# A change to a kernel

A Trainium2 kernel in raw Bass. Each change is traced through the code before it is run; then its result is given, and at the end why.

## The inputs

From the reference program:

~~~python
D_MODEL = 1024
BATCH = 1
SEQ = 512
DEPTH = 1
CHUNK = 64
HEAD_DIM = 64
RWKV_HEADS = 8
D_RWKV = RWKV_HEADS * HEAD_DIM
DECAY_LORA = 64
ICLR_LORA = 64
DECAY_SCALE = 0.606531
GN_EPS = 64e-5
ATT_HEADS = 8
D_ATT = ATT_HEADS * HEAD_DIM
IDX_HEADS = 8
IDX_DIM = 64
TOPK_MAX = 256
Q_BLOCK = 128
NORM_EPS = 1e-6
N_RWKV_COLS = 3 * D_RWKV + DECAY_LORA + ICLR_LORA + D_RWKV
N_DSA_COLS = 3 * D_ATT + D_ATT + IDX_HEADS * IDX_DIM + IDX_DIM + IDX_HEADS
N_MERGE_COLS = 2 * D_MODEL
N_IN = N_RWKV_COLS + N_DSA_COLS + N_MERGE_COLS
RWKV_SPLITS = (D_RWKV, 2 * D_RWKV, 3 * D_RWKV, 3 * D_RWKV + DECAY_LORA,
               3 * D_RWKV + DECAY_LORA + ICLR_LORA)
DSA_SPLITS = (D_ATT, 2 * D_ATT, 3 * D_ATT, 4 * D_ATT,
              4 * D_ATT + IDX_HEADS * IDX_DIM,
              4 * D_ATT + IDX_HEADS * IDX_DIM + IDX_DIM)
_first_inputs = first_inputs
_narrow_inputs = first_inputs
GRID_W = 64
CTX_LEN = 256
D_MIX = D_MODEL
CONV_CH = D_MIX // 2
CONV_WIDTH = 31
def setup_inputs(seed=0):
    out = dict(first_inputs(seed))
    for name, value in second_inputs(seed + 1).items():
        if name != "x":
            out[name + "_2"] = value
    for name, value in third_inputs(seed + 2).items():
        if name != "x":
            out[name + "_3"] = value
    return out
def setup_inputs(seed=0):
    import zlib
    import numpy as np
    out = dict(_drawn_inputs(seed))
    spreads = {}
    factors = {'q_gain': 5.89,
     'k_gain': 7.6,
     'b_mod_2': 2.92,
     'norm_mix_g_2': 8.0,
     'conv_b_2': 7.84,
     'conv_ln_g_2': 8.0,
     'conv_ln_b_2': 8.0,
     'rpb_2': 8.0,
     'norm_ffn_g_2': 6.184}
    for name, (base, spread) in spreads.items():
        noise = np.random.default_rng([zlib.crc32(name.encode()), seed]).standard_normal(out[name].shape)
        drawn = base * np.exp(spread * noise) if base else spread * noise
        out[name] = jnp.asarray(drawn.astype(out[name].dtype))
    for name, factor in factors.items():
        out[name] = (out[name] * factor).astype(out[name].dtype)
    return out
~~~

## The kernel

This version passes the check below. Parts that the changes do not touch are left out, as marked.

~~~python
from contextlib import ExitStack, nullcontext
import numpy as np
import concourse.bass as bass
from concourse import mybir
F32 = mybir.dt.float32
ALU = mybir.AluOpType
ACT = mybir.ActivationFunctionType
AXX = mybir.AxisListType.X
MUL, ADD, SUB, MAX, MIN = ALU.mult, ALU.add, ALU.subtract, ALU.max, ALU.min
P = 128
T = 512
D = 1024
KD = D // P
TB = T // P
L = 256
HD = 64
BIG = 1e30
BANKS = 8
# ... lines 19 to 22 left out
EVEN_SUMMED = (1, 2, 3, 4, 5, 6, 7, 11, 12, 13, 14)
ODD_SUMMED = [0, 1, 2, 3, 4] + [6 * G - 1 + i for G in range(1, 4) for i in (0, 1, 2, 4, 5)]
SLOT = 4096
DECAY = 0.606531
E_ = 16
CAP = 64
FE = 2048
class Counter:
    def __init__(self, sem):
        self.sem, self.total, self.base = sem, 0, 0
# ... lines 33 to 35 left out
    def at(self, n):
        return self.base + n
class Line:
    def __init__(self, eng, own):
        self.eng, self.own, self.last = eng, own, None
    def __call__(self, ins, sig=None, step=1):
        sig = sig or self.own
# ... lines 43 to 46 left out
    def after(self, sig, n):
        self.eng.wait_ge(sig.sem, sig.at(n))
# ... lines 49 to 74 left out
def mask_arrays():
    i = np.arange(P)
    row, col = i[:, None], i[None, :]
# ... lines 78 to 85 left out
    row, col = i[:, None] % 64, np.arange(64)[None, :]
    c16 = row // 16 == col // 16
    half = {"L16": (row > col) & c16, "L": row > col, "U16": (row < col) & c16, "Uoff": (row < col) & ~c16,
            "I": row == col, "quarter": row % 32 == col}
    return np.concatenate([m[k].astype(np.float32) for k in MASKS] + [half[k].astype(np.float32) for k in HALF_MASKS], 1)
class Chip:
    def __init__(self, nc, ctx, arrays, plan):
        self.nc, self.ctx, self.A, self.plan = nc, ctx, arrays, plan
        def sb(name, shape, dt=F32):
            return ctx.enter_context(nc.sbuf_tensor(name, shape, dt))
        self.xT = sb("xT", [P, KD, T])
# ... lines 97 to 101 left out
        self.msk = sb("masks", [P, len(MASKS) * P + len(HALF_MASKS) * 64])
# ... lines 103 to 105 left out
        self.mod2 = sb("mod2", [P, 48, 2])
        self.sm = sb("small", [P, 192])
        self.eps = sb("eps", [P, 5])
        self.ps = ctx.enter_context(nc.psum_tensor("ps", [P, BANKS, 512], F32))
        self.S = {}
# ... lines 111 to 113 left out
        more = [self.slot(10, 2), self.hT[:, :, :], self.slot(8, 2), self.slot(6, 2), self.slot(2, 2)]
# ... lines 115 to 122 left out
        for i, slot in enumerate(START_SLOTS):
# ... lines 124 to 126 left out
        summed = [own - 4, own - 3, own, own + 1, out, out + 1] + [last + i for i in EVEN_SUMMED] + [last + 15 + i for i in ODD_SUMMED]
# ... lines 128 to 135 left out
        for sem, n in self.ends:
# ... lines 137 to 140 left out
    def counter(self, name):
        if name not in self.S:
            self.S[name] = Counter(self.ctx.enter_context(self.nc.semaphore(name)))
        return self.S[name].rebase()
    def counters(self, *names):
        return [self.counter(n) for n in names]
    def v(self, name, i=0, n=None):
        a, w = AT[name]
        return self.vec[:, a + i:a + i + (n or 1)]
    def m(self, name):
        i = MASKS.index(name)
        return self.msk[:, i * P:(i + 1) * P]
# ... lines 153 to 157 left out
    def slot(self, i, n=1, kt=None):
        a = self.W[:, i:i + n, :].rearrange("p s n -> p (s n)")
        return a.rearrange("p (k t) -> p k t", t=T)
# ... lines 161 to 192 left out
    def weight_parts(self, i):
        w = self.block_view(i)
        j = self.sum_order[i]
        rooms = self.w_rooms
# ... lines 197 to 199 left out
    def activation_parts(self, source=None):
# ... lines 201 to 224 left out
    def part(v, dve):
        (a11, a12, a21, a22), (s1, s2, s3, s4) = ch.weight_parts(i)
        if n == 0:
            ch.block_wait(dve, i)
        out, x, y, op = ((s1, a21, a22, ADD), (s2, s1, a11, SUB), (s3, a11, a21, SUB), (s4, a12, s2, SUB))[n]
        v(dve.tensor_tensor(out, x, y, op), ch.S["weight_sums"])
# ... lines 231 to 233 left out
def activation_sum(ch, n, source=None):
    def part(v, dve):
        (b11, b12, b21, b22), (t1, t2, t3, t4) = ch.activation_parts(source)
        out, x, y = ((t1, b12, b11), (t2, b22, t1), (t3, b22, b12), (t4, t2, b21))[n]
        v(dve.tensor_tensor(out, x, y, SUB), ch.S["h_sums"])
    return part
def activation_sums(ch, source=None):
# ... lines 241 to 243 left out
def seven_tiles(ch, tiles, b, natural, dst, before=None, plain_first=False):
    by_act = ch.S["tile_scalar_done"]
    copied = sum(t[5][0] is not None for t in tiles) + 1
    d11, d12, d21, d22 = dst
# ... lines 248 to 254 left out
        def part(v, dve, ps, sig):
            if after_copy:
                v.after(by_act, copied)
            for out, x, op in steps:
                got = ps.rearrange("p (m t) -> p m t", m=2)
                v(dve.tensor_tensor(out, x, got, op), sig if out is steps[-1][0] else None)
        return part
    evictions = {1: (first, None), 6: (None, add((d12, d11, ADD), after_copy=True)), 7: (None, add((d21, d12, ADD))),
                 5: (None, add((d22, d21, ADD), (d12, d12, ADD))), 3: (None, add((d12, d12, ADD))),
                 4: (None, add((d21, d21, SUB))), 2: (None, add((d11, d11, ADD)))}
    if plain_first:
# ... lines 266 to 272 stand in the diff
    def taken(ps):
# ... lines 274 to 288 stand in the diff
        into(v, dve, d12, taken(ps), low, sig)
    def summed(op, out, gain):
        def part(v, dve, ps, sig):
            v(dve.tensor_tensor(u, u, taken(ps), op))
            into(v, dve, out, u, gain, sig)
# ... lines 294 to 305 stand in the diff
            a.after(vector_done, done)
            for square in parts:
                square(a, act)
        return part
    beside.add(5, scalar=squares(6, norm.square(0), norm.square(1)), vector=None)
    beside.add(6, scalar=squares(7, norm.square(2), norm.square(3)), vector=norm.gather(1))
# ... lines 312 to 318 stand in the diff
    return x[:, 0:2, 0:L], x[:, 0:2, L:T], x[:, 2:4, 0:L], x[:, 2:4, L:T]
def product_operands(ch, i, p, source):
    (a11, a12, a21, a22), (s1, s2, s3, s4) = ch.weight_parts(i)
    (b11, b12, b21, b22), (t1, t2, t3, t4) = ch.activation_parts(source)
    return {1: (a11, b11, 0, 0), 2: (a12, b21, 0, 0), 3: (s4, b22, 4, 0), 4: (a22, t4, 0, 4), 5: (s1, t1, 1, 1),
            6: (s2, t2, 2, 2), 7: (s3, t3, 3, 3)}[p]
def project(ch, nblocks, tiles, ahead=None, extra_sync=None, vector_first=None, vector_after=None, scalar_after=None,
            banks=BANKS, tensor_beside={}, vector_beside={}, scalar_beside={}, norm=None, normed_from=0, order=None, split=None,
# ... lines 327 to 329 left out
    R = banks
    order = order or list(range(R))
# ... lines 332 to 490 left out
    ch.used = first + nblocks
# ... lines 492 to 497 left out
    dst, bias, first = band
    n = dst.shape[2]
    def part(v, dve, ps, sig):
        v(dve.tensor_tensor(dst, ps.rearrange("p (g r) -> p g r", r=32)[:, :, first:first + n],
                            bias.unsqueeze(2).to_broadcast([P, 4, n]), ADD), sig)
# ... lines 503 to 524 left out
    dst, bias, first = band
    n = dst.shape[2]
    def part(a, act, ps, sig):
        for g in range(4):
            a(act.activation(dst[:, g, :], ps[:, 32 * g + first:32 * g + first + n], ACT.Identity, bias=bias[:, g:g + 1]),
              sig if g == 3 else None)
# ... lines 531 to 536 left out
    a(act.activation(out, src, ACT.Ln, bias=eps, scale=scale))
    a(act.activation(out, out, ACT.Exp, scale=-0.5), done)
# ... lines 539 to 542 left out
class Norm:
    def __init__(self, ch, src, dst, ntok, gain, shift, bank, sq, room, tag="", order=None, banded=False):
        self.order, self.banded = order or list(range(src.shape[1])), banded
        self.ch, self.src, self.dst, self.n, self.gain, self.bias = ch, src, dst, ntok, gain, shift
        self.kt, self.bank = src.shape[1], ch.ps[:, bank, 0:ntok]
        self.sq, self.rstd, self.tmp = sq[:, :, 0:ntok], room[:, 0, 0:ntok], room[:, 1:3, 0:ntok]
        self.squares, self.gathered, self.sums, self.rooted, self.scaled, self.shifted = ch.counters(
            *[tag + n for n in ("norm_squares", "norm_gathered", "norm_sums", "norm_root", "norm_scaled", "norm_shifted")])
    def room(self, k):
        return self.sq[:, 0 if k == 0 else 1 + (k - 1) % 3, :]
    def square(self, k):
        def part(a, act):
            if k >= 4:
                a.after(self.gathered, k - 3)
            a(act.square(self.room(k), self.src[:, self.order[k], :]), self.squares)
        return part
    def gather(self, k):
        def part(v, dve):
            v.after(self.squares, k + 1)
            v(dve.tensor_tensor(self.room(0), self.room(0), self.room(k), ADD), self.gathered)
        return part
    def sum(self, pe):
        pe.wait_ge(self.gathered.sem, self.gathered.at(self.kt - 2))
        pe.matmul(self.bank, self.ch.m("ones"), self.room(0), start=True, stop=False)
        pe.wait_ge(self.squares.sem, self.squares.at(self.kt))
        pe.matmul(self.bank, self.ch.m("ones"), self.room(self.kt - 1), start=False, stop=True).then_inc(self.sums.sem, 1)
        self.sums.total += 1
    def square_quarter(self, i):
        n, cols = self.order[6], slice(i * L, (i + 1) * L)
        def part(a, act):
            a(act.square(self.tmp[:, i, :].rearrange("p (m t) -> p m t", m=2), self.src[:, n:n + 2, cols]), self.squares)
        return part
    def sum_six(self, pe):
        pe.wait_ge(self.gathered.sem, self.gathered.at(5))
        pe.matmul(self.bank, self.ch.m("ones"), self.room(0), start=True, stop=False, skip_group_check=True)
    def sum_quarter(self, pe, i):
        pe.wait_ge(self.squares.sem, self.squares.at(7 + i))
        for m in range(2):
            ins = pe.matmul(self.bank[:, i * L:(i + 1) * L], self.ch.m("ones"), self.tmp[:, i, m * L:(m + 1) * L],
                            start=False, stop=m == 1, skip_group_check=True)
        return ins
    def sum_quarters(self, pe):
        self.sum_six(pe)
        self.sum_quarter(pe, 0)
        self.sum_quarter(pe, 1).then_inc(self.sums.sem, 1)
# ... lines 588 to 590 left out
    def root(self, a, act):
# ... lines 592 to 600 left out
    def scale(self, v, dve):
# ... lines 602 to 610 left out
class ChainedNorm:
    def __init__(self, ch, gain, gain2, sq, order):
        self.ch, self.order, self.kt, self.sq = ch, order, KD, sq
        self.src, self.dst, self.g, self.g2 = ch.xT, ch.hT, gain, gain2
        self.sum_bank, self.turn_bank, self.both_rooms, self.first_room = (ch.ps[:, i, :] for i in (0, 1, 6, 7))
        self.columns, self.both = ch.sm[:, 0:16].rearrange("p (k c) -> p k c", c=2), ch.sm[:, 16:24]
        self.r1, self.t, self.r2, self.half = (ch.sm[:, 168 + 4 * i:172 + 4 * i] for i in range(4))
        self.rows = sq[0:2, 0, :]
# ... lines 619 to 628 left out
    def square(self, k):
        def part(a, act):
            if k >= 4:
                a.after(self.sums, k - 3)
            a(act.square(self.sq[:, k % 4, :], self.src[:, self.order[k], :]), self.squares)
        return part
    def sum(self, k):
        def part(pe):
            pe.wait_ge(self.squares.sem, self.squares.at(k + 1))
            if k == 0:
                pe.wait_ge(self.columns_ready.sem, self.columns_ready.at(1))
            pe.matmul(self.sum_bank[0:2, :], self.columns[:, self.order[k], :], self.sq[:, k % 4, :], start=k == 0,
                      stop=k == KD - 1).then_inc(self.sums.sem, 1)
# ... lines 642 to 655 left out
    def root(self, a, act):
        a.after(self.turned, 1)
        a(act.activation(self.r1, self.turned_sums(0), ACT.Sqrt, bias=self.ch.eps[:, 0:1], scale=1.0 / D), self.rooted)
        a.after(self.second, 1)
        a(act.activation(self.r2, self.t, ACT.Sqrt, bias=self.ch.eps[:, 0:1]), self.second_root)
# ... lines 661 to 678 left out
    def spread(self, pe):
        pe.wait_ge(self.inverted.sem, self.inverted.at(1))
        for room, r in ((self.both_rooms, self.r2), (self.first_room, self.r1)):
# ... lines 682 to 686 left out
    def scale(self, v, dve):
# ... lines 688 to 693 left out
        def part(v, dve):
            v.after(self.spread_out, 2)
            v(dve.scalar_tensor_tensor(self.src[:, k, :], self.src[:, k, :], self.g[:, k:k + 1], self.first_room, MUL, MUL))
# ... lines 697 to 699 left out
def seq(*parts):
    def run(*engine):
        for part in parts:
            part(*engine)
    return run
class Beside:
    def __init__(self):
        self.tensor, self.scalar, self.vector = {}, {}, {}
    def add(self, where, tensor=None, scalar=None, vector=None):
        place = int(np.floor(where))
        for parts, key, part in ((self.tensor, where, tensor), (self.scalar, place, scalar),
                                 (self.vector, place, vector)):
            if part:
                parts[key] = seq(parts[key], part) if key in parts else part
    def project(self, ch, nblocks, tiles, **options):
        project(ch, nblocks, tiles, tensor_beside=self.tensor, scalar_beside=self.scalar,
                vector_beside=self.vector, **options)
def beside_stream(norm, n0=0):
    vector_done = norm.ch.S["tile_vector_done"]
    def square(k):
        def part(a, act):
            a.after(vector_done, n0 + k + 1)
            norm.square(k)(a, act)
        return part
# ... lines 724 to 727 left out
def both(one, other):
    return {n: seq(*[parts[n] for parts in (one, other) if n in parts]) for n in {*one, *other}}
ADA_ORDER = [1024, 0, 1536, 512]
def block1_start(ch, block):
    nc, A, ps = ch.nc, ch.A, ch.ps
    got_vec, got_masks, got_rest = ch.counters("vectors_loaded", "masks_loaded", "other_masks_loaded")
    got_x = ch.counters(*[f"x_loaded{i}" for i in range(4)])
    zeroed, conditions, squares, gathered, sums, rooted, rows, staged, turned, ready = ch.counters(
        "conditions_zeroed", "conditions_ready", "norm_squares", "norm_gathered", "norm_sums", "norm_root", "ada_rows",
        "rows_staged", "rows_turned", "h_ready")
    sq, rstd = ch.slot(4, 2), ch.slot(6)[:, 0, :]
    ada = (0, 1, 4, 5)
    for n, b in enumerate(ada):
        ch.free_at[b] = (rows.sem, rows.at(n + 1))
# ... lines 742 to 767 left out
    def _(pe):
        pe.wait_ge(got_masks.sem, got_masks.at(16))
        pe.wait_ge(gathered.sem, gathered.at(KD - 2))
        pe.matmul(ps[:, 7, :], ch.m("ones"), sq[:, 0, :], start=True, stop=False)
        pe.wait_ge(squares.sem, squares.at(KD))
        pe.matmul(ps[:, 7, :], ch.m("ones"), sq[:, KD - 1, :], start=False, stop=True).then_inc(sums.sem, 1)
# ... lines 774 to 858 left out
    at = [woven.index(t) for group in groups for t in group]
    beside = Beside()
# ... lines 861 to 863 left out
        beside.project(ch, 16, woven, banks=4, ahead=1, extra_sync=load, joined=block, early=early)
def rwkv_prepare(ch, beside, k_at, r_at, g_at):
    ps = ch.ps
# ... lines 867 to 869 left out
    before, cum, inverse = ch.slot(8), ch.slot(5), ch.slot(10)
    aux = ch.counter("aux_loaded")
    (sq_ready, th_ready, products, lora_out, roots, cum_ready, exps, cml_ready, bonus_in) = ch.counters(
        "key_square_ready", "tanh_ready", "chunk_products", "lora_read", "roots_ready", "cum_ready",
        "exps_done", "cml_ready", "bonus_in_ready")
    by_dve = ch.S["tile_vector_done"]
# ... lines 876 to 899 left out
    def bonus_sums(pe):
        for j in range(4):
            pe.wait_ge(roots.sem, roots.at(j + 1))
# ... lines 903 to 908 left out
        def part(a, act):
            for j in (first, first + 1):
                for i, (out, bias) in enumerate(((before, "w0"), (key, "a0"))):
                    a.after(products, 2 * j + i + 1)
                    a(act.activation(out[:, j, :], ps[:, 4 + 2 * (j - first) + i, :], ACT.Sigmoid, bias=ch.v(bias, j)),
                      lora_out)
# ... lines 915 to 919 left out
        a(act.activation(kka, kka, ACT.Exp, scale=-0.5), roots)
    def exponents(a, act):
        a.after(cml_ready, 1)
        a(act.activation(inverse, cum, ACT.Exp, scale=-1.0), exps)
# ... lines 924 to 971 left out
    nc, ps = ch.nc, ch.ps
# ... lines 973 to 975 left out
    order = [0, 2, 1, 3, 4, 6, 5, 7]
    place = {h: q for q, h in enumerate(order)}
    room = ch.ring.rearrange("p r n -> p (r n)").rearrange("p (i n) -> p i n", n=2048)
# ... lines 979 to 990 left out
    plain = [("copy", D2, XD, D_), ("copy", XD2, D_, XD), ("copy", D_, XD2, D2), ("both", None, D2, None),
             ("add", INV, D_, INV), ("copy", D2, XD, D_), ("add", INV, D2, INV), ("copy", XD2, INV, "I"),
             ("copy", D2, XO, XD2), ("add", D_, D2, INV), ("add", D_, D2, D_), ("add", D_, D2, D_),
             ("copy", XD, LK, D_), ("w2", None, XD, "v")]
# ... lines 995 to 1113 left out
                v(dve.tensor_tensor(group(INV, g), group(XD, g), wide(ch.half_mask("I")), ADD), evacuated)
# ... lines 1115 to 1142 left out
    nc, ps = ch.nc, ch.ps
# ... lines 1144 to 1199 left out
    beside = Beside()
# ... lines 1201 to 1206 left out
    tiles = [(0, "N", s * P, ch.hT, T, copy_to(v_keys[:, s, :])) for s in range(4)]
    beside.project(ch, 1, tiles, banks=2, ahead=4)
def rwkv_output(ch):
    nc, ps = ch.nc, ch.ps
# ... lines 1211 to 1215 left out
    cen, sq = ch.slot(0), [ch.rpiece(9 + i) for i in range(4)]
    q, k = ch.slot(9), ch.slot(10)
    grams, masked, y_sum, y_out, sums, cen_out, sq_out, roots = ch.counters(
        "grams", "grams_masked", "y_sum", "y_out", "y_means", "y_centred", "y_squares", "y_roots")
# ... lines 1220 to 1258 left out
        def part(pe):
            pe.wait_ge(y_out.sem, y_out.at(j + 1))
            pe.wait_ge(masked.sem, masked.at(16))
            pe.matmul(ps[:, B0 + j, :], ch.m("blk64"), yT[:, j, :], start=True, stop=True).then_inc(sums.sem, 1)
            sums.total += 1
        return part
    def square_mean(j):
        def part(pe):
            pe.wait_ge(sq_out.sem, sq_out.at(j + 1))
            pe.matmul(ps[:, B0 + j, :], ch.m("blk64"), sq[j], start=True, stop=True).then_inc(sums.sem, 1)
            sums.total += 1
# ... lines 1270 to 1291 left out
        def part(a, act):
            a.after(y_sum, j + 1)
            a(act.copy(yT[:, j, :], ps[:, B0 + 4 + j % 2, :]), y_out)
        return part
    def square(a, act):
        for j in range(4):
            a.after(cen_out, j + 1)
            a(act.square(sq[j], cen[:, j, :]), sq_out)
# ... lines 1300 to 1306 left out
    beside = Beside()
# ... lines 1308 to 1315 left out
    tiles = [(3 * b, "T", j * P, ch.hT, T, copy_to(dst[:, j, :])) for b, dst in ((0, q), (1, k)) for j in range(4)]
    beside.project(ch, 4, tiles, banks=2, ahead=1)
def head_norm(ch, beside, places, tiles, mask, width, bank, sq, rt, eps_col=0):
    ps = ch.ps
    squares, sums, roots, normed = ch.counters("hn_squares", "hn_sums", "hn_roots", "hn_normed")
    def square(i):
        def part(a, act):
            if i >= 4:
                a.after(sums, i - 3)
            a(act.square(sq[:, i % 4, :], tiles[i][0]), squares)
        return part
    def total(i):
        def part(pe):
            pe.wait_ge(squares.sem, squares.at(i + 1))
            if i >= 2:
                pe.wait_ge(roots.sem, roots.at(i - 1))
            pe.matmul(ps[:, bank + i % 2, :], ch.m(mask), sq[:, i % 4, :], start=True, stop=True).then_inc(sums.sem, 1)
# ... lines 1333 to 1343 left out
        def part(v, dve):
            x, gain = tiles[i]
            v.after(roots, i + 1)
            v(dve.reciprocal(rt[:, i % 4, :], rt[:, i % 4, :]))
            v(dve.scalar_tensor_tensor(x, x, gain, rt[:, i % 4, :], MUL, MUL), normed)
# ... lines 1349 to 1354 left out
class Attention:
    def __init__(self, ch, units, scale, bank, width, room, sinks=False):
        self.ch, self.units, self.scale, self.sinks = ch, units, scale, sinks
# ... lines 1358 to 1360 left out
        self.bank = bank
        wide = room.rearrange("p k t -> p (k t)")
        self.S = [wide[:, i * 768:(i + 1) * 768] for i in range(3)]
# ... lines 1364 to 1392 left out
    def tensor(self, i):
        def part(pe):
# ... lines 1395 to 1407 left out
            if 3 <= i < self.N + 3:
                u, gi = self.units[i - 3], self.group[i - 3]
                pe.wait_ge(self.copied.sem, self.copied.at(i - 2))
                if gi >= 2:
                    pe.wait_ge(self.taken.sem, self.taken.at(gi - 1))
# ... lines 1413 to 1416 left out
                ins.then_inc(self.summed.sem, 1)
# ... lines 1418 to 1436 left out
                    v(dve.tensor_reduce(stat[:, 0:1], s[:, 0:u["cols"]], AXX, MAX))
# ... lines 1438 to 1481 left out
class PairAttention:
# ... lines 1483 to 1524 left out
    def values(self, pe, i, part=0, parts=1):
        if 0 <= i < self.N:
            u, g = self.pairs[i], self.group[i]
            if part == 0:
                pe.wait_ge(self.copied.sem, self.copied.at(2 * i + 2))
                if g >= 2:
                    pe.wait_ge(self.taken.sem, self.taken.at(g - 1))
# ... lines 1532 to 1537 left out
            if part == parts - 1:
                ins.then_inc(self.summed.sem, 1)
                self.summed.total += 1
    def tensor(self, i):
        j = i - self.lag
        parts = 2 if self.lag > 2 and i + 1 >= self.N else 1
# ... lines 1544 to 1599 left out
    def spread(self, beside, places):
# ... lines 1601 to 1634 left out
def dsa_scores(ch):
# ... lines 1636 to 1656 left out
    def row(s):
# ... lines 1658 to 1670 left out
def dsa_select(ch):
    score, bias = ch.slot(8), ch.slot(7)
    best = ch.sm[:, 152:160]
    def run(v, dve):
        v(dve.tensor_copy(bias[:, 0, 0:P], ch.m("adm")))
        for s in range(1, 4):
            n = P * (s + 1)
            row = score[:, s, 0:n]
# ... lines 1679 to 1684 left out
def dsa_attention(ch, tiles):
    q, k, v, gate, bias, out = (ch.slot(9), ch.slot(10), ch.slot(4), ch.slot(3), ch.slot(7), ch.slot(11))
    pairs, both = [], (slice(0, 64), slice(64, 128))
# ... lines 1688 to 1722 left out
            def part(v, dve, ps, sig, n=4 * b + j):
                v(dve.tensor_tensor(merged[:, n, :], ps, ga[:, n, :], MUL), sig)
# ... lines 1725 to 1743 left out
            def part(v, dve, ps, sig, n=4 * b + j):
                v.after(opened, 4 * (n // 4) + 4)
                v(dve.tensor_tensor(tmp[:, n % 4, :], ps, gb[:, n, :], MUL), sig)
                v(dve.tensor_tensor(merged[:, n, :], merged[:, n, :], tmp[:, n % 4, :], ADD))
# ... lines 1748 to 1787 left out
    def part(v, dve):
        for o, j, c, g in ((24, 8, 0, "norm_mix_g_2"), (32, 8, 1, "norm_mix_g_2"), (40, 32, 0, "norm_ffn_g_2")):
            v(dve.scalar_tensor_tensor(ch.sm[:, o:o + 8], ch.mod2[:, j:j + 8, c], 1.0, ch.v(g, 0, 8), ADD, MUL))
# ... lines 1791 to 1802 left out
def conv_norm(ch, y, sq, room, bank):
    ps = ch.ps
    mean, rstd = room[:, 0, :], room[:, 1, :]
    sums, centred, squares, root, made = ch.counters("cn_sums", "cn_centred", "cn_squares", "cn_root", "cn_made")
# ... lines 1807 to 1813 left out
    def square_total(pe):
        for j in range(4):
            pe.wait_ge(squares.sem, squares.at(j + 1))
# ... lines 1817 to 1824 left out
    def scale(v, dve):
# ... lines 1826 to 1828 left out
    def square(a, act):
        for j in range(4):
            a.after(centred, j + 1)
            a(act.square(sq[:, j, :], y[:, j, :]), squares)
# ... lines 1833 to 1835 left out
    def finish(a, act):
        for j in range(4):
            a.after(centred, 5 + j)
            a(act.activation(y[:, j, :], sq[:, j, :], ACT.Silu, bias=ch.v("conv_ln_b_2", j),
                             scale=ch.v("conv_ln_g_2", j)), made)
# ... lines 1841 to 1845 left out
    def part(line, dve):
        line.after(norm.shifted, KD)
        for i in (10, 9):
            line(dve.memset(ch.slot(i).rearrange("p (n a) t -> p n (a t)", n=2)[:, :, 768:1024], 0.0))
    return part
def scale_table(ch, h):
    def part(line, dve):
        line.after(ch.S["bias_loaded"], 16 * (h + 1))
        t = bias_tables(ch)[h % 4][:, 0:768].rearrange("p (c r) -> p c r", r=8)
        outside = ch.m("win")[:, 0:96].unsqueeze(2).to_broadcast([P, 96, 8])
        line(dve.scalar_tensor_tensor(t, t, HD ** 0.5, outside, MUL, ADD))
    return part
def neighbourhood_attention(ch, block, finish_convolution):
# ... lines 1859 to 1870 left out
    pairs, both = [], (slice(0, 64), slice(64, 128))
# ... lines 1872 to 1896 left out
        def part(a, act):
            a.after(multiplied, s + 1)
            a(act.copy(v[4 + s], ch.ps[:, 7 - s, :]), there)
# ... lines 1900 to 1916 left out
def block2_mixer(ch, norm):
# ... lines 1918 to 1925 left out
    def load_tables(sp):
        norm.wait(sp, KD - 1)
# ... lines 1928 to 1953 left out
    (total, square_total), (square, take_root, finish), (centre, scale) = conv_norm(ch, y, ch.slot(5), ch.slot(6), 7)
    vector_beside = {5 + 2 * j: conv_taps(ch, vpad, y, j) for j in range(4)}
    project(ch, 5, tiles, banks=7, vector_first=clear_ends,
            vector_after=seq(clear_context_bias(ch, norm), scale_table(ch, 0), scale_table(ch, 1), centre, scale), norm=norm,
            normed_from=4, ahead=2, extra_sync=load_tables, tensor_beside={20: total, 22: square_total},
# ... lines 1959 to 1967 stand in the diff
        sp.dma_start(wr, ch.A["w_router_2"].rearrange("(k p) e -> p k e", p=P)).then_inc(aux.sem, 16)
        aux.total += 16
    def weigh(v, dve):
        v(dve.memset(weighted, 0.0))
        v.after(aux, 16)
        for k in range(KD):
            shift = ch.mod2[:, 24 + k, 0:1]
# ... lines 1975 to 1978 left out
                v(dve.scalar_tensor_tensor(constant, wr[:, k, :], shift, constant, MUL, ADD))
    ch.keep_parts(ch.slot(0, 2).rearrange("p k t -> p (k t)"), [ch.W[:, 6, :], ch.W[:, 9, :]])
    ch.counter("h_sums")
# ... lines 1982 to 1988 stand in the diff
    for n in range(4):
        beside.add(1 + n, vector=weight_sum(ch, out + 1, n))
    def gain_pairs(v, dve):
        v(dve.tensor_copy(ch.sm[:, 48:56], ch.mod2[:, 24:32, 0]))
    beside.add(5, vector=seq(weigh, gain_pairs))
# ... lines 1994 to 1998 left out
def router_views(ch):
    row = ch.mstage[:, :, :].rearrange("p a c -> p (a c)")
# ... lines 2001 to 2003 left out
def affinity_views(ch):
    row = ch.mstage[:, :, :].rearrange("p a c -> p (a c)")
# ... lines 2006 to 2008 left out
def route(ch, norm, block, ntiles):
    ps = ch.ps
    wr, weighted, constant = router_views(ch)
    hN = ch.slot(0, 2).rearrange("p a t -> p (a t)").rearrange("p (s d) -> p s d", d=D)
# ... lines 2013 to 2019 stand in the diff
    wide, rooted = (x.unsqueeze(2).to_broadcast([P, 4, E_]) for x in (st, rstd))
# ... lines 2021 to 2030 stand in the diff
        ch.stream(sp, ch.used + len(ch.slots) - 3)
        sp.wait_ge(evicted.sem, evicted_all)
        ch.stream(sp, ch.used + len(ch.slots))
    @block.tensor
    def _(pe):
        def by_rows(a):
            return a.rearrange("p (t r) -> p r t", t=4)
        def turn_rows(n):
            if n >= 3:
                pe.wait_ge(copied.sem, copied.at(n - 2))
            for j in range(4):
                k, s = 4 * (n % 2) + j, n // 2
# ... lines 2043 to 2064 stand in the diff
        for n in range(3):
            turn_rows(n)
        pe.wait_ge(softmax_steps.sem, softmax_steps.at(1))
# ... lines 2068 to 2070 left out
        for j in range(4):
            for t in range(4):
                ins = pe.matmul(ps[32 * j:32 * j + 32, 7, 4 * t:4 * t + 4], ch.m("ident")[:, t::4], gains[:, :, :, j],
                                start=True, stop=True)
# ... lines 2075 to 2080 stand in the diff
        ins.then_inc(chosen_turned.sem, 1)
        pe.wait_ge(marked.sem, marked.at(1))
        ones, count = ch.m("ones"), ps[:, 1, 128:192]
        pe.matmul(count, ch.m("mUI"), sel, start=True, stop=False, skip_group_check=True)
        pe.matmul(count[64:128, :], ones[0:64, 0:64], sel[0:64, :], start=False, stop=False, skip_group_check=True)
# ... lines 2086 to 2088 left out
        ins.then_inc(counted.sem, 1)
        for sig, n in ((quarter_logits, 1), (turned, 8), (logits, 1), (roots_turned, 1), (aff_turned, 1), (spread, 1),
                       (chosen_turned, 1), (counted, 1)):
            sig.total += n
    @block.scalar
    def _(act):
        a = Line(act, ch.S["scalar_step"])
        def copy_rows(n):
# ... lines 2097 to 2104 stand in the diff
        for n in range(3):
            copy_rows(n)
        for n in range(3, 8):
            copy_rows(n)
        a.after(spread, 1)
        a(act.copy(ch.sm[:, 56:72], ps[:, 7, 0:16]), taken)
    @block.vector
    def _(dve):
# ... lines 2113 to 2123 left out
        v(dve.reciprocal(st, st))
        v(dve.tensor_tensor(aff, aff, wide, MUL), softmax_steps)
        v.after(aff_turned, 1)
# ... lines 2127 to 2133 stand in the diff
        v.after(counted, 1)
        v(dve.tensor_tensor(place, ps[:, 1, 128:192].rearrange("p (s e) -> p s e", e=E_),
                            sel.rearrange("p (s e) -> p s e", e=E_), MUL))
    return (copied, copied.at(8)), (taken, taken.at(1))
LAST_ORDER = [0, 2, 1, 3, 4, 6, 5, 7]
RAW_POOL, RAW_VECTOR = [0, 2, 1, 3, 4, 5], [6, 7]
def experts(ch, block, rows_there, gains_there):
# ... lines 2141 to 2179 left out
    def _(pe):
        def gather(e):
# ... lines 2182 to 2187 left out
            for bank, c in halves(e):
# ... lines 2189 to 2192 left out
                ins.then_inc(gathered.sem, 1)
# ... lines 2194 to 2240 left out
        def last_down(i):
            b, half, part = first + 12 * (E_ - 1) + 8 + i, i // 2, i % 2
# ... lines 2243 to 2255 left out
        def last_scatter(m):
            e, half = E_ - 1, m // 2
            pe.wait_ge(y_ready.sem, y_ready.at(e + 1 + half))
# ... lines 2259 to 2347 left out
    def _(dve):
# ... lines 2349 to 2359 left out
        def modulated_rows(e):
            for i, (bank, c) in enumerate(halves(e)):
# ... lines 2362 to 2366 left out
                gain, shift = (columns[:, tiles, n, :].unsqueeze(3).to_broadcast([P, tiles.stop - tiles.start, 2, CAP]) for n in (0, 1))
# ... lines 2368 to 2403 left out
    def _(pool):
        for n in RAW_POOL:
            pool.wait_ge(added.sem, added.at(8 * (E_ - 1) + LAST_ORDER.index(n) + 1))
            pool.tensor_scalar(raw[:, n, :], ch.xT[:, n, :], norm.both[:, n:n + 1], None, MUL).then_inc(raw_ready.sem, 1)
# ... lines 2408 to 2430 left out
def even_gating(ch, beside, n0):
# ... lines 2432 to 2435 left out
    gain, shift, bs, ws = c[:, 0:D], c[:, D:2 * D], c[:, 2 * D:2 * D + 512], c[:, 2 * D + 512:3 * D]
# ... lines 2437 to 2439 left out
    loaded, var_ready, root, normed, mixed, gated = ch.counters(
        "aux_loaded", "var_ready", "ln_root", "ln_normed", "mixed", "gated")
    def load(sp):
        sp.dma_start(c[:, 0:3 * D], ch.A["gmlp"]).then_inc(loaded.sem, 16)
        loaded.total += 16
    def variances(s):
        def part(line, dve):
            for i in range(2):
                line(dve.bn_stats(stats[:, s, i, :], v[:, s, i * 512:(i + 1) * 512]))
            line(dve.bn_aggr(mv[:, s, :], stats[:, s].rearrange("p i c -> p (i c)")),
                 var_ready if s == 3 else None)
# ... lines 2451 to 2542 left out
            def part(v, dve, ps, sig, n=per * b + j):
                v(dve.tensor_tensor(ch.xT[:, n, :], ps, ch.xT[:, n, :], ADD), sig)
# ... lines 2545 to 2557 left out
    def part(a, act):
        a.after(by_dve, done)
        a(act.activation(x, x, function), sig)
    return part
def even_start(ch, norm, raw, raws, block):
# ... lines 2563 to 2571 left out
        def part(pe):
            if k in RAW_VECTOR:
                pe.wait_ge(raw_written.sem, raw_written.at(RAW_VECTOR.index(k) + 1))
            else:
                pe.wait_ge(raw_ready.sem, raw_ready.at(max(RAW_POOL.index(i) for i in range(k + 1)) + 1))
# ... lines 2577 to 2581 left out
        def part(v_, dve, ps, sig, j=j):
            v_.after(there, 1)
            v_(dve.tensor_tensor(u[:, j, :], ps, roots, MUL), sig)
        tiles.append((0, "T", j * P, raw, T, (None, part)))
    for k in range(KD):
        beside.add(-1 + k / KD, raw_wait(k))
# ... lines 2588 to 2670 left out
    def square(a, act):
        a.after(summed, 0)
        head_squares(ch, a, act, 3, None)
# ... lines 2674 to 2676 left out
        def part(v, dve):
            v.after(rooted, 1)
            head_scaled(ch, v, dve, h, scaled)
# ... lines 2680 to 2691 left out
        def part(v, dve):
            v.after(turned, h + 1)
            v(dve.scalar_tensor_tensor(Z[:, h, :], ps[:, banks[h], :], ch.v("hgrn_head_norm_g_3", 4 * G + h), Z[:, h, :],
                                       MUL, MUL), complete)
# ... lines 2696 to 2701 left out
def odd_group(ch, G, norm, block):
# ... lines 2703 to 2735 left out
        def part(a, act):
            x = quarters((F, B)[d])[quarter]
            a.after(by_dve, 6 * d + done)
            a(act.activation(x, x, ACT.Sigmoid), sigmoids)
# ... lines 2740 to 2751 left out
        def part(a, act):
            x = quarters(Z)[quarter]
            a.after(by_dve, doneQ + done)
            a(act.activation(x, x, ACT.Silu), silus)
        return part
    def multiply(quarter, n):
        def part(v, dve):
            v.after(silus, n)
            for d in range(2):
                x = quarters(qd[d])[quarter]
                v(dve.tensor_tensor(x, x, quarters(Z)[quarter], MUL), queried if d else None)
        return part
    def open_gate(quarter, done):
        def part(a, act):
            x = quarters(Z)[quarter]
            a.after(by_dve, doneZ + done)
            a(act.activation(x, x, ACT.Silu))
# ... lines 2769 to 2810 left out
    def output(h):
        def part(pe):
            pe.wait_ge(stepped.sem, stepped.at(14))
            pe.wait_ge(masked.sem, masked.at(h + 1))
            if h >= 2:
                pe.wait_ge(done.sem, done.at(h - 1))
# ... lines 2817 to 2827 left out
            ins.then_inc(summed.sem, 1)
# ... lines 2829 to 2831 left out
        def part(a, act):
            a.after(bounds, 4 * d + 4)
            x = (F, B)[d]
            a(act.activation(x, x, ACT.Ln), logged)
        return part
    def exponents(d):
        def part(a, act):
            a.after(scanned, d + 1)
            x = (F, B)[d]
            a(act.activation(qd[d], x, ACT.Exp))
            a(act.activation(ed[d], x, ACT.Exp, scale=-1.0), decayed)
        return part
    def to_natural(d):
        def part(a, act):
            a.after(turned, d + 1)
            for s in range(4):
                a(act.copy(ed[d][:, s, :], ps[:, 3 + s, :]), natural)
        return part
    def square(h):
        def part(a, act):
            a.after(summed, h + 1)
            head_squares(ch, a, act, h, None)
        return part
    def root(h):
        def part(a, act):
            sums, roots = (x[:, 4 * h:4 * h + 4] for x in head_roots(ch))
            inverse_root(a, act, roots, sums, 1.0 / P, ch.eps[:, 0:1], rooted)
# ... lines 2859 to 2870 left out
        def part(v, dve):
            v.after(decayed, d + 1)
            v(dve.tensor_copy(end[d].rearrange("p (j c) -> p j c", c=8),
                              qd[d].rearrange("p j (c t) -> p j c t", t=64)[:, :, :, 0 if d else 63]))
            v(dve.tensor_tensor(kd[d], kd[d], ed[d], MUL))
        return part
    def end_keys(d):
        def part(v, dve):
            v(dve.tensor_tensor(ed[d].rearrange("p j (c t) -> p (j c) t", t=64),
                                kd[d].rearrange("p j (c t) -> p (j c) t", t=64),
                                end[d].unsqueeze(2).to_broadcast([P, 32, 64]), MUL), ended)
# ... lines 2882 to 2908 left out
        def part(v, dve):
            v.after(rooted, h + 1)
            head_scaled(ch, v, dve, h, done)
# ... lines 2912 to 2993 left out
def write_out(ch, norm, out):
    done = ch.counter("output_written")
    rows = out.rearrange("(k p) t -> p k t", p=P)
    with nullcontext(ch.block) as block:
# ... lines 2998 to 3006 left out
        def _(sp):
            for k in range(0, KD, 2):
                norm.wait(sp, k + 1)
                sp.dma_start(rows[:, k:k + 2, :], ch.xT[:, k:k + 2, :]).then_inc(done.sem, 16)
            sp.wait_ge(done.sem, 16 * (KD // 2))
# ... lines 3012 to 3055 left out
~~~

## The check

Each version is built for the chip and then run in the instruction-level simulator with its race detector on. The run must end, and the outputs must be finite and agree with the reference within bounds. A version can fail by a data race, a semaphore race, a deadlock, NaN or inf, wrong values, a read of memory that it has not written, or a refusal by the build. The simulator fills memory that was never written with NaN and refuses most reads of bytes that still belong to an earlier tile. The race detector takes semaphore waits and drains, with what follows from them, as order. Queue order serves between TensorE's matmuls and transposes, except in the row-tile case below; on another engine it does not order a compute instruction's write after an earlier compute instruction's read, whatever the distance. It also counts as data races, when nothing orders them, two engines on one PSUM bank and 32-partition quadrant, reads included; two matmuls from different row tiles of one tiling mode into one bank and quadrant; and two Pool instructions in which different Q7 cores both read or both write the same 16 partitions, the cores being counted from each operand's start partition. A wait on an engine's compute instruction covers its earlier compute instructions. Most reads of SBUF or PSUM bytes last written under another tensor's name are refused, padding included.

## Change 1, to the kernel above

~~~diff
--- before.py
+++ after.py
@@ -266,7 +266,7 @@
         evictions[2], evictions[6] = (None, add((d11, d11, ADD), after_copy=True)), (None, add((d12, d12, ADD)))
     for p in PLAIN_FIRST if plain_first else PRODUCTS:
         tiles.append((b, ("W", p, natural), 0, None, T, evictions[p]))
-def seven_into_stream(ch, tiles, b, n, source, room, gains=None):
+def seven_into_stream(ch, tiles, b, n, source, room, gains=None, last_half=None):
     d11, d12, d21, d22 = quarters(ch.xT[:, n:n + 4, :])
     u = room.rearrange("p (m t) -> p m t", m=2)
     low, high = (gains[n:n + 2], gains[n + 2:n + 4]) if gains else (None, None)
@@ -274,15 +274,15 @@
         return ps.rearrange("p (m t) -> p m t", m=2)
     def first(a, act, ps, sig):
         a(act.copy(u, taken(ps)), sig)
-    def into(v, dve, out, x, gain, sig=None):
+    def into(v, dve, out, x, gain, sig=None, half=None):
         if gain:
             for m in range(2):
-                v(dve.scalar_tensor_tensor(out[:, m, :], x[:, m, :], gain[m], out[:, m, :], MUL, ADD), sig if m else None)
+                v(dve.scalar_tensor_tensor(out[:, m, :], x[:, m, :], gain[m], out[:, m, :], MUL, ADD), sig if m else half)
         else:
             v(dve.tensor_tensor(out, out, x, ADD), sig)
-    def plain(out, gain):
+    def plain(out, gain, half=None):
         def part(v, dve, ps, sig):
-            into(v, dve, out, taken(ps), gain, sig)
+            into(v, dve, out, taken(ps), gain, sig, half)
         return part
     def two(v, dve, ps, sig):
         into(v, dve, d22, taken(ps), high)
@@ -294,12 +294,71 @@
         return part
     evictions = {1: (first, plain(d11, low)), 2: (None, plain(d11, low)), 6: (None, summed(ADD, d12, low)),
                  7: (None, summed(ADD, d22, high)), 5: (None, two), 4: (None, summed(SUB, d21, high)),
-                 3: (None, plain(d12, low))}
+                 3: (None, plain(d12, low, last_half))}
     for p in STREAM_ORDER:
         tiles.append((b, ("W", p, False), 0, source, T, evictions[p]))
 STREAM_ORDER = (1, 2, 6, 7, 5, 4, 3)
 STREAM_DONE = [2, 3, 0, 1, 6, 7, 4, 5]
-def norm_beside_seven(norm, beside, summed=True):
+class QuarterSums:
+    def __init__(self, ch, banks, sq, more):
+        self.ch, self.banks, self.rows = ch, [ch.ps[:, i, :] for i in banks], more[0:2, 0, :]
+        self.total, self.rooms, self.low, self.high = sq[:, 0, :], [sq[:, i, :] for i in range(4)], more[:, 1, :], more[:, 2, :]
+        self.squares, self.gathered, self.sums, self.tile_done = ch.counters(
+            "norm_squares", "norm_gathered", "norm_sums", "last_tile_half")
+    def tile(self, k):
+        def part(a, act):
+            a(act.square(self.rooms[k], self.ch.xT[:, STREAM_DONE[k], :]), self.squares)
+        return part
+    def quarter(self, room, n, half, need=0):
+        def part(a, act):
+            if need:
+                a.after(self.gathered, need)
+            x = self.ch.xT[:, n:n + 2, half * L:(half + 1) * L]
+            a(act.square(room.rearrange("p (m t) -> p m t", m=2), x), self.squares)
+        return part
+    def last_tiles(self, vector_done, done):
+        def part(a, act):
+            a.after(self.gathered, 2)
+            for m, (sig, n) in enumerate(((self.tile_done, 1), (vector_done, done))):
+                a.after(sig, n)
+                a(act.square(self.rooms[2][:, m * L:(m + 1) * L], self.ch.xT[:, 4 + m, L:T]), self.squares)
+        return part
+    def add(self, x, squared, cols=slice(0, T), sig=None):
+        def part(v, dve):
+            v.after(self.squares, squared)
+            v(dve.tensor_tensor(self.total[:, cols], self.total[:, cols], x, ADD), sig)
+        return part
+    def add_tile(self, k):
+        return self.add(self.rooms[k], k + 1, sig=self.gathered)
+    def add_quarter(self, room, half, squared):
+        cols = slice(half * L, (half + 1) * L)
+        return seq(self.add(room[:, 0:L], squared[0], cols), self.add(room[:, L:T], squared[1], cols, self.gathered))
+    def beside(self, beside):
+        done = self.ch.S["tile_vector_done"]
+        def after(n, *parts):
+            def part(a, act):
+                a.after(done, n)
+                for square in parts:
+                    square(a, act)
+            return part
+        beside.add(5, scalar=after(6, self.tile(0), self.tile(1)))
+        beside.add(6, scalar=after(7, self.tile(2), self.tile(3)), vector=self.add_tile(1))
+        beside.add(7, vector=seq(self.add_tile(2), self.add_tile(3)))
+        beside.add(8, scalar=after(9, self.quarter(self.low, 4, 0)))
+        beside.add(9, vector=self.add_quarter(self.low, 0, (5, 5)))
+        beside.add(11, None, after(12, self.quarter(self.high, 6, 1)), self.add_quarter(self.high, 1, (6, 6)))
+        beside.add(12, None, after(13, self.quarter(self.rooms[1], 6, 0, 1)), self.add_quarter(self.rooms[1], 0, (7, 7)))
+        beside.add(13, None, self.last_tiles(done, 14), self.add_quarter(self.rooms[2], 1, (8, 9)))
+    def sum_half(self, pe, half):
+        cols = slice(half * L, (half + 1) * L)
+        pe.wait_ge(self.gathered.sem, self.gathered.at(6 + half))
+        pe.matmul(self.banks[half][:, cols], self.ch.m("ones"), self.total[:, cols], start=True, stop=True).then_inc(self.sums.sem, 1)
+        self.sums.total += 1
+    def root_half(self, a, act, half, done):
+        cols = slice(half * L, (half + 1) * L)
+        a.after(self.sums, 1 + half)
+        a(act.activation(self.rows[:, cols], self.banks[half][0:2, cols], ACT.Sqrt, bias=self.ch.eps[0:2, 0:1], scale=1.0 / D), done)
+def norm_beside_seven(norm, beside):
     vector_done = norm.ch.S["tile_vector_done"]
     def squares(done, *parts):
         def part(a, act):
@@ -312,7 +371,7 @@
     beside.add(7, vector=seq(norm.gather(2), norm.gather(3)))
     beside.add(12, scalar=squares(13, norm.square(4), norm.square(5), norm.square_quarter(0)))
     beside.add(12, vector=seq(norm.gather(4), norm.gather(5)))
-    beside.add(13, norm.sum_quarters if summed else None, squares(14, norm.square_quarter(1)))
+    beside.add(13, norm.sum_quarters, squares(14, norm.square_quarter(1)))
 def quarters(x, natural=False):
     if natural:
         return x[:, 0:2, 0:L], x[:, 2:4, 0:L], x[:, 0:2, L:2 * L], x[:, 2:4, L:2 * L]
@@ -1959,9 +2018,10 @@
             scalar_beside={20: square, 22: take_root}, vector_beside=vector_beside)
     neighbourhood_attention(ch, ch.used - 1, finish)
     both, tiles, out = ch.slot(7, 2), [], ch.used
+    norm = QuarterSums(ch, (7, 5), ch.slot(4), ch.slot(5))
     for b in range(2):
-        seven_into_stream(ch, tiles, b, 4 * b, both, ch.slot(3)[:, b, :], [ch.mod2[:, 16 + n, 0:1] for n in range(8)])
-    norm = Norm(ch, ch.xT, None, T, None, None, 7, ch.slot(4), ch.slot(5), order=STREAM_DONE)
+        seven_into_stream(ch, tiles, b, 4 * b, both, ch.slot(3)[:, b, :], [ch.mod2[:, 16 + n, 0:1] for n in range(8)],
+                          norm.tile_done if b else None)
     wr, weighted, constant = router_views(ch)
     aux = ch.counter("aux_loaded")
     def load(sp):
@@ -1982,7 +2042,7 @@
     def warm_root(a, act):
         a(act.activation(ch.sm[:, 188:189], ch.eps[:, 3:4], ACT.Sqrt, bias=ch.eps[:, 2:3]))
     beside = Beside()
-    norm_beside_seven(norm, beside, summed=False)
+    norm.beside(beside)
     first_sums = [activation_sum(ch, n, both) for n in (0, 1)] + [weight_sum(ch, out, n) for n in (0, 1)]
     last_sums = [x for n in (2, 3) for x in (activation_sum(ch, n, both), weight_sum(ch, out, n))]
     beside.add(-1, scalar=warm_root, vector=seq(*first_sums, *last_sums))
@@ -2013,7 +2073,7 @@
     aff, place = affinity_views(ch)
     gains = ch.sm[:, 40:56].rearrange("p (a q j) -> p a q j", a=2, q=2)
     row, sel = ch.slot(4)[0:E_, 0, :], ch.slot(4)[:, 1, 0:64]
-    logit, root = ch.slot(4)[:, 3, :], norm.rstd[0:2, :]
+    logit, root = ch.slot(4)[:, 3, :], norm.rows
     best = ch.sm[0:E_, 152:160]
     st = ch.sm[:, 96:100]
     rstd = ch.sm[:, 104:108]
@@ -2021,10 +2081,10 @@
     ready, evicted = ch.S["tile_ready"], ch.S["tile_vector_done"]
     ready_all, evicted_all = ready.at(ntiles), evicted.at(ntiles)
     (quarter_logits, quarters_taken, logits, roots, roots_turned, inverted, turned, copied, softmax_steps, expd, aff_turned,
-     spread, taken, chosen, chosen_turned, marked, counted) = ch.counters(
+     spread, taken, picked, chosen, chosen_turned, marked, counted) = ch.counters(
         "router_quarters", "scores", "router_logits", "norm_root", "roots_turned", "norm_inverted", "turned",
         "turned_copied", "route_steps", "route_exp", "affinities_turned", "gains_spread", "gains_taken",
-        "maxima_ready", "places_turned", "rows_staged", "rows_turned")
+        "eight_picked", "maxima_ready", "places_turned", "rows_staged", "rows_turned")
     @block.sync
     def _(sp):
         sp.wait_ge(ready.sem, ready_all)
@@ -2043,22 +2103,28 @@
                 ins = pe.transpose(by_rows(ps[:, 2 + n % 3, :])[:, 32 * j:32 * j + 32, :], ch.xT[:, k, s * P:(s + 1) * P],
                                    ch.m("ident"))
             ins.then_inc(turned.sem, 1)
-        norm.sum_six(pe)
-        norm.sum_quarter(pe, 0)
+        def feature_logits(tiles):
+            for k in tiles:
+                g = k % 4
+                ins = pe.matmul(ps[32 * g:32 * g + 32, 6, :], weighted[:, k, :], ch.xT[:, k, :], start=k < 4, stop=k >= 4)
+            return ins
+        def keep_busy(n):
+            pe.matmul(ps[:, 0, 0:n], ch.m("ones"), ch.msk[:, 0:n], start=True, stop=True)
+        pe.wait_ge(evicted.sem, evicted.at(7))
+        feature_logits(range(4))
+        norm.sum_half(pe, 0)
+        pe.wait_ge(evicted.sem, evicted.at(13))
+        feature_logits((6, 7))
         pe.wait_ge(evicted.sem, evicted_all)
-        for k in range(KD):
-            g = k % 4
-            ins = pe.matmul(ps[32 * g:32 * g + 32, 6, :], weighted[:, k, :], ch.xT[:, k, :], start=k < 4, stop=k >= 4)
-        ins.then_inc(quarter_logits.sem, 1)
-        norm.sum_quarter(pe, 1).then_inc(norm.sums.sem, 1)
-        norm.sums.total += 1
+        feature_logits((4, 5)).then_inc(quarter_logits.sem, 1)
         pe.matmul(ps[:, 1, 64:80], ch.m("ones"), constant, start=True, stop=True)
+        norm.sum_half(pe, 1)
         pe.wait_ge(quarters_taken.sem, quarters_taken.at(1))
         for s in range(4):
             ins = pe.matmul(ps[:, 1, s * E_:(s + 1) * E_], logit[:, s * P:(s + 1) * P], ch.half_mask("quarter")[:, 0:E_],
                             start=True, stop=True)
         ins.then_inc(logits.sem, 1)
-        pe.wait_ge(roots.sem, roots.at(1))
+        pe.wait_ge(roots.sem, roots.at(2))
         for s in range(4):
             ins = pe.transpose(ps[:, 0, 2 * s:2 * s + 2], root[:, s * P:(s + 1) * P], ch.m("ident")[0:2, 0:2])
         ins.then_inc(roots_turned.sem, 1)
@@ -2075,6 +2141,10 @@
         ins.then_inc(spread.sem, 1)
         for n in range(3, 8):
             turn_rows(n)
+        for n in range(3, 8):
+            pe.wait_ge(picked.sem, picked.at(n))
+            keep_busy(T)
+            keep_busy(L)
         pe.wait_ge(chosen.sem, chosen.at(1))
         for s in range(4):
             ins = pe.transpose(ps[:, 6, s * E_:(s + 1) * E_], row[:, s * P:(s + 1) * P], ch.m("ident")[0:E_, 0:E_])
@@ -2097,8 +2167,8 @@
             a.after(turned, n + 1)
             a(act.activation(hN[:, n // 2, (n % 2) * 512:(n % 2 + 1) * 512], ps[:, 2 + n % 3, :], ACT.Identity,
                              scale=rstd[:, n // 2:n // 2 + 1], bias=ch.eps[:, 2:3]), copied)
-        a.after(norm.sums, 1)
-        a(act.activation(root, norm.bank[0:2, :], ACT.Sqrt, bias=ch.eps[0:2, 0:1], scale=1.0 / D), roots)
+        for half in range(2):
+            norm.root_half(a, act, half, roots)
         a(act.activation(ch.sm[:, 188:189], ch.eps[:, 3:4], ACT.Exp))
         a.after(expd, 1)
         a(act.activation(aff, aff, ACT.Exp), expd)
@@ -2127,7 +2197,7 @@
         from_row = ps[0:E_, 5, :]
         for n in range(CAP // 8):
             v(dve.max(best, from_row))
-            v(dve.match_replace(row, best, from_row, -1.0), chosen if n == CAP // 8 - 1 else None)
+            v(dve.match_replace(row, best, from_row, -1.0), chosen if n == CAP // 8 - 1 else picked)
             from_row = row
         v.after(chosen_turned, 1)
         v(dve.tensor_scalar(sel, ps[:, 6, 0:64], 0.0, None, ALU.is_lt), marked)
~~~

### Trace

1. The hunks, in order.
 - `seven_into_stream` gains `last_half`; product 3's m=0 instruction may signal it.
 - `QuarterSums` is new: `slot(4)` rooms 0–3, `slot(5)` rows 1 and 2, `rows` = `slot(5)[0:2,0,:]`, PSUM banks 7 and 5, and a semaphore `last_tile_half`.
 - `norm_beside_seven` loses its `summed` flag.
 - `block2_mixer` builds `QuarterSums` before the tiles and passes `tile_done` for b=1; `norm.beside(beside)` replaces the old call.
 - `route` takes `norm.rows` and adds semaphore `eight_picked`.
 - The PE part splits the bank 6 feature logits three ways, sums in halves and waits for two roots; `keep_busy` writes bank 0.
 - The scalar part takes two half roots; `match_replace` signals `picked`.

2. Which tile completes which quarter? `STREAM_ORDER` is (1,2,6,7,5,4,3), so b=0 is tiles 0–6 and b=1 tiles 7–13, one `tile_vector_done` each. For b=0, d21 and d22 (xT 2,3) end with product 4, tile 5, count 6; d12 ends with tile 6, count 7. `after(6, tile(0), tile(1))` squares xT 2,3 and `after(7, ...)` squares xT 0,1. For b=1, d11 ends at count 9, d22 at 12, d21 at 13, d12 at 14. The second line of `two` is left out of the diff. The counterpart `5: add((d22, ...), (d12, ...))` and the old squaring of d21/d22 at count 6 agree with this. The calls use 9 for (4, half 0), 12 for (6, half 1), 13 for (6, half 0) and 14 for the last. Every square follows its data.

3. Are all features counted once? Tiles 0–3 enter whole; tiles 4,5 by the low quarter and `last_tiles`; tiles 6,7 by `high` and `rooms[1]`. `quarter` puts tile n in `room[:,0:L]` and n+1 in `room[:,L:T]`, and `add_quarter` adds both into the same `cols`. The total is complete: no gap and no double count.

4. Squares run 1–4 for the tiles, 5 low, 6 high, 7 `rooms[1]`, 8 and 9 the last pair. The waits are 2, 3, 4, (5,5), (6,6), (7,7), (8,9). Gathered goes 1, 2, 3 by tile, 4 low, 5 high, 6 `rooms[1]`, 7 last. Half 0 is complete at 6 and half 1 at 7, as `6 + half` asks.

5. Is a room overwritten before it is read? `rooms[1]` is rewritten after `gathered` 1, the completion of `add_tile(1)`. `rooms[2]` is rewritten after 2. `total` is room 0, and its square precedes squares 2. While PE reads `total[:,0:L]`, the remaining vector writes go to columns L:T. `row` later overwrites room 0, but `match_replace` follows turned affinities, a PE result issued after both half sums, and that wait covers earlier PE reads.

6. Could the vector and scalar lines wait on each other? The earlier version's vector part at place 12 needed a square that the scalar line made after count 13, so a place runs after its own tile's eviction. At place 12 the vector waits for squares 7; the scalar makes it after count 13 and `gathered` 1, both already met. At place 13 the vector first issues tile 13's halves (`tile_done` 1, then count 14), then waits for squares 8 and 9. No cycle appears.

7. `last_tile_half`: for m=0, `v(..., half)` signals after xT[4,L:T]; m=1 signals the tile. `last_tiles` squares xT[4+m,L:T] after exactly those. For b=0 `half` is None and the line uses its own counter, as before. `Line`'s inner lines are left out; the existing chain `v(dve.tensor_tensor(u, u, ...))` then `into(... u ...)` already needs it to order successive vector instructions, which the additions onto `total` need too.

8. `slot(5)` rows 1 and 2 are now first written at count 9 and 12 instead of 13 and 14. Could they hold activation sums that b=1 products still read? Four sums of `[P,2,L]`-or-larger quarters would have to share space that the visible code reserves only for the norm; `activation_parts` is left out. The visible users here are slots 0, 1, 3, 4, 6–9. Nothing printed puts another live value in slot 5.

9. Feature logits: `evicted.at(7)` gives xT 0–3 final, and `weigh`, at place 5, precedes tile 6's eviction, so `weighted` is covered. Count 13 covers xT 6,7; count 14 covers 4,5. Each 32-partition quadrant gets `start` from k<4 and `stop` from k+4: g=2,3 by 6,7, then g=0,1 by 4,5. The Trainium skill states that `first_mm` clears only the bank and quadrants written, and these four quadrants are separate.

10. Does bank 6 still hold a tile? With the default `banks=BANKS` and order 0–7, tile 6 uses bank 6 and tile 13 bank 5. Count 7 is then the release of bank 6. Under that default bank 7 held tile 7, evicted before `gathered` 6; bank 5 is written after `evicted_all`. The `project` call itself is left out; with seven banks tile 13 would lie in bank 6 and collide. That stays an unseen line, not a finding.

11. Half roots: scalar reads bank 7 `[0:2,0:L]` after sums 1, and PE moves to banks 6, 1 and 5 meanwhile. It reads bank 5 columns L:T after sums 2. The skill treats two engines on one bank and quadrant as a collision, so the next writes matter: the gains spread in bank 7 and the turned affinities in bank 5 come after `roots.at(2)`. `rows`, banks and `eps[0:2]` all start at partition 0. `sum_half` adds to `sums.total`, replacing the removed increment.

12. `picked` rises for n=0 to 6, seven in all, and `keep_busy` waits for 3 to 7: satisfiable, and the vector loop needs nothing from PE meanwhile. Bank 0 last held the turned roots, which feed the affinities and so are read before the first pick. `msk` is wide enough for 512 columns, since `MASKS` holds at least ones, ident, mUI, blk64, adm and win. `chosen` still fires on n=7.

13. Two semaphores are added, and the full set of names cannot be formed here. Removed waits: `sum_six`'s gathered 5 and the quarters' squares 7 and 8, replaced by gathered 6 and 7, which imply the squares.

14. Printed lines show no fault. The riskiest new access is the early write of bank 6 before tile 13 is evicted, closed by `pe.wait_ge(evicted.sem, evicted.at(7))` under eight banks. Next is the earlier use of slot 5, whose other possible owner is unseen. The forecast is that the version passes.

Verdict before the run: it passes the check (chance of passing: 80 in 100).

### Result

The version passed the check. It also gave the right result on a Trainium2 chip.

## Why change 1 passed

A near version failed with a data race:

~~~text
PsumBankConflict: PSUM bank conflict (core 0): PE WRITE(ps) and the earlier Activation READ(ps) both use PSUM bank 7, partitions 0-31, and nothing orders them: the earlier instruction is Activation instruction #420 and engine PE is only synchronized with Activation instructions through #419.
Prior Instruction I-8574 : ACT Activation wait:S[norm_sums]>=3 out=[dt.float32@work_set+10240:[[24576, 2], [1, 256]]] in=[dt.float32@ps_set+3584:[[4096, 2], [1, 256]], dt.float32@eps_set:[[5, 2], [1, 1]], 0.0009765625, 0] func=ActivationFunctionType.Sqrt  update:S[norm_root]++1
[cut]
~~~

From that version to this one:

~~~diff
--- before.py
+++ after.py
@@ -301,6 +301,6 @@
 STREAM_DONE = [2, 3, 0, 1, 6, 7, 4, 5]
 class QuarterSums:
-    def __init__(self, ch, bank, sq, more):
-        self.ch, self.bank, self.rows = ch, ch.ps[:, bank, :], more[0:2, 0, :]
+    def __init__(self, ch, banks, sq, more):
+        self.ch, self.banks, self.rows = ch, [ch.ps[:, i, :] for i in banks], more[0:2, 0, :]
         self.total, self.rooms, self.low, self.high = sq[:, 0, :], [sq[:, i, :] for i in range(4)], more[:, 1, :], more[:, 2, :]
         self.squares, self.gathered, self.sums, self.tile_done = ch.counters(
@@ -353,10 +353,10 @@
         cols = slice(half * L, (half + 1) * L)
         pe.wait_ge(self.gathered.sem, self.gathered.at(6 + half))
-        pe.matmul(self.bank[:, cols], self.ch.m("ones"), self.total[:, cols], start=True, stop=True).then_inc(self.sums.sem, 1)
+        pe.matmul(self.banks[half][:, cols], self.ch.m("ones"), self.total[:, cols], start=True, stop=True).then_inc(self.sums.sem, 1)
         self.sums.total += 1
     def root_half(self, a, act, half, done):
         cols = slice(half * L, (half + 1) * L)
         a.after(self.sums, 1 + half)
-        a(act.activation(self.rows[:, cols], self.bank[0:2, cols], ACT.Sqrt, bias=self.ch.eps[0:2, 0:1], scale=1.0 / D), done)
+        a(act.activation(self.rows[:, cols], self.banks[half][0:2, cols], ACT.Sqrt, bias=self.ch.eps[0:2, 0:1], scale=1.0 / D), done)
 def norm_beside_seven(norm, beside):
     vector_done = norm.ch.S["tile_vector_done"]
@@ -2019,5 +2019,5 @@
     neighbourhood_attention(ch, ch.used - 1, finish)
     both, tiles, out = ch.slot(7, 2), [], ch.used
-    norm = QuarterSums(ch, 7, ch.slot(4), ch.slot(5))
+    norm = QuarterSums(ch, (7, 5), ch.slot(4), ch.slot(5))
     for b in range(2):
         seven_into_stream(ch, tiles, b, 4 * b, both, ch.slot(3)[:, b, :], [ch.mod2[:, 16 + n, 0:1] for n in range(8)],
~~~

The easiest place to break is the second half sum. In `route`, PE issues `norm.sum_half(pe, 0)`, then the remaining `feature_logits` and `norm.sum_half(pe, 1)`. Meanwhile the scalar engine runs `root_half` on the first half's sums. PE's waits in between are `evicted.at(13)`, `evicted_all` and `gathered.at(7)`. They follow evictions and squares, not the first root; PE waits for `roots.at(2)` only afterwards.

In the near version both halves used one bank, 7, in different columns. The message names a PE write and the earlier Activation read #420 on bank 7, partitions 0-31, with PE synchronized only through #419. That read is 256 wide, starts at `ps_set+3584` (7 × 512) and feeds a Sqrt that updates `norm_root`: the first half's root. The PE write is not printed as an instruction; it is likely the second half's matmul.

The rule, from the check and the PSUM skill page, is that two engines must not use one bank and quadrant at the same time, even in disjoint columns. `QuarterSums(ch, (7, 5), ...)` with `self.banks[half][:, cols]` puts the second sum in bank 5. Bank 7 is next written by the gain spread, after `pe.wait_ge(roots.sem, roots.at(2))`. The passing run on the chip agrees; the near version on a chip is not run.

The trace in hindsight. Step 11 decided it: the scalar engine reads bank 7 while PE moves to banks 6, 1 and 5, and the later writes wait for `roots.at(2)`. Recounts agree: gathered reaches 6 and 7, squares 9, and `picked` seven. Step 14 ranked the early write of bank 6 as riskiest; the near version's run shows the first root's bank as the place that actually broke. Steps 7, 8 and 10 rested on left-out lines: `Line`, `activation_parts` and the `project` call. The pass settles those doubts for the simulator, and the chip gave the right result in its own run.

To carry over. When a reduction is split into halves so that another engine reads the first while TensorE writes the second, check that the halves lie in different PSUM banks or quadrants, or that TensorE waits for the first read. Disjoint columns of one bank and quadrant are not enough.
